# A change to a kernel

A Trainium2 kernel in raw Bass. Each change is traced through the code before it is run; then its result is given, and at the end why.

## The inputs

From the reference program:

~~~python
D_MODEL = 1024
BATCH = 1
SEQ = 512
DEPTH = 1
D_MIX = D_MODEL
GLA_WIDTH = D_MIX // 2
GLA_HEADS = 4
GLA_DV = GLA_WIDTH // GLA_HEADS
GLA_DK = GLA_DV // 2
GLA_KW = GLA_HEADS * GLA_DK
GLA_GATE_RANK = 16
GLA_TAU = 16.0
GLA_CHUNK = 64
ATT_WIDTH = D_MIX - GLA_WIDTH
ATT_HEADS = 8
ATT_HD = ATT_WIDTH // ATT_HEADS
ROT_DIM = ATT_HD // 4
ROPE_THETA = 500000.0
DILATED_PATTERNS = ((128, 1), (512, 4), (2048, 16))
ATT_BLOCK = 128
D_FF = 2816
EPS = 1e-6
IN_SIZES = (GLA_KW, GLA_KW, GLA_WIDTH, GLA_WIDTH, GLA_GATE_RANK, ATT_WIDTH, ATT_WIDTH, ATT_WIDTH)
D_IN = GLA_KW * 2 + GLA_WIDTH * 2 + GLA_GATE_RANK + ATT_WIDTH * 3
kernel_name = "hymba_gla_dilated_macaron_layer"
_drawn_inputs = setup_inputs
def setup_inputs(seed: int = 0) -> dict:
    key = jax.random.key(seed)
    ks = jax.random.split(key, 20)
    f32 = jnp.float32
    def nrm(k, shape, fan_in):
        return jax.random.normal(k, shape, f32) * (fan_in ** -0.5)
    def gain(k, shape):
        return 1.0 + 0.02 * jax.random.normal(k, shape, f32)
    x = jax.random.normal(ks[0], (BATCH, SEQ, D_MODEL), f32)
    positions = jnp.broadcast_to(jnp.arange(SEQ, dtype=jnp.int32)[None, :], (BATCH, SEQ))
    return {
        "x": x,
        "positions": positions,
        "ffn1_norm": gain(ks[1], (DEPTH, D_MODEL)),
        "ffn1_w1": nrm(ks[2], (DEPTH, D_MODEL, D_FF), D_MODEL),
        "ffn1_w3": nrm(ks[3], (DEPTH, D_MODEL, D_FF), D_MODEL),
        "ffn1_w2": nrm(ks[4], (DEPTH, D_FF, D_MODEL), D_FF),
        "mix_norm": gain(ks[5], (DEPTH, D_MODEL)),
        "w_in": nrm(ks[6], (DEPTH, D_MODEL, D_IN), D_MODEL),
        "gla_w_a2": nrm(ks[7], (DEPTH, GLA_GATE_RANK, GLA_KW), GLA_GATE_RANK),
        "gla_b_a": 0.01 * jax.random.normal(ks[8], (DEPTH, GLA_KW), f32),
        "gla_out_norm": gain(ks[9], (DEPTH, GLA_WIDTH)),
        "att_out_norm": gain(ks[10], (DEPTH, ATT_WIDTH)),
        "w_out": nrm(ks[11], (DEPTH, D_MIX, D_MODEL), D_MIX),
        "ffn2_norm": gain(ks[12], (DEPTH, D_MODEL)),
        "ffn2_w1": nrm(ks[13], (DEPTH, D_MODEL, D_FF), D_MODEL),
        "ffn2_w3": nrm(ks[14], (DEPTH, D_MODEL, D_FF), D_MODEL),
        "ffn2_w2": nrm(ks[15], (DEPTH, D_FF, D_MODEL), D_FF),
        "final_norm": gain(ks[16], (D_MODEL,)),
    }
def setup_inputs(seed=0):
    import zlib
    import numpy as np
    out = dict(_drawn_inputs(seed))
    spreads = {}
    factors = {'ffn1_norm': 4.655,
     'gla_b_a': 25.91,
     'gla_out_norm': 156.916,
     'att_out_norm': 87.273,
     'ffn2_norm': 25.359,
     'final_norm': 23.348}
    for name, (base, spread) in spreads.items():
        noise = np.random.default_rng([zlib.crc32(name.encode()), seed]).standard_normal(out[name].shape)
        drawn = base * np.exp(spread * noise) if base else spread * noise
        out[name] = __import__('jax').numpy.asarray(drawn.astype(out[name].dtype))
    for name, factor in factors.items():
        out[name] = (out[name] * factor).astype(out[name].dtype)
    return out
~~~

## The kernel

This version passes the check below. Parts that the changes do not touch are left out, as marked.

~~~python
import math
from contextlib import ExitStack
import numpy as np
import concourse.bass as bass
from concourse import mybir
F32 = mybir.dt.float32
F32R = mybir.dt.float32r
I32 = mybir.dt.int32
U32 = mybir.dt.uint32
ALU = mybir.AluOpType
ACT = mybir.ActivationFunctionType
P = 128
D = 1024
S = 512
KC = D // P
ST = S // P
# ... lines 17 to 19 left out
GLA_W, GLA_H, GLA_DV, GLA_DK, GLA_KW, GLA_RANK, CHUNK = 512, 4, 128, 64, 256, 16, 64
ATT_W, ATT_H, HD, ROT = 512, 8, 64, 16
NCH = S // CHUNK
EPS = 1e-6
# ... lines 24 to 26 left out
T_GQ, T_GK, T_GR, T_AQ, T_AK, T_GA = 0, 2, 4, 8, 9, 16
UP_W, A_W, V_W = 2 * D, 2 * D, 4 * S
# ... lines 29 to 32 left out
BANK_CREDIT = 4
WARM = 3
G_FFN1, G_MIX, G_FFN2, G_FINAL, G_GLA, G_ATT, G_BA = 0, 8, 16, 24, 32, 36, 40
N_GAINS = 42
C_ID, C_ONE, C_STRIP, C_TRI, C_SCAN, C_FREQ, C_SGN, C_EPS = 0, 128, 256, 768, 1280, 1792, 1793, 1794
N_CONST = 1795
# ... lines 39 to 47 stand in the diff
FAR = -1e30
def layer_program(nc, xT_in, positions, gains_in, up1, down1, w_proj, w_ga, w_v, w_a2, w_o, up2, down2,
                  const_in, outT):
    ctx = ExitStack()
    with ctx:
        def sb(name, shape, dt=F32, scope=ctx):
            return scope.enter_context(nc.sbuf_tensor(name, shape, dt))
        def sem(name):
            return ctx.enter_context(nc.semaphore(name))
# ... lines 57 to 64 left out
        projT = sb("projT", [P, 17, S], F32, mix_low)
# ... lines 66 to 71 left out
        cat_lo = sb("cat_lo", [P, GLA_H, S], F32R, cat_low)
        sb("over_cat_lo", [P, 17 - T_GR - GLA_H, S], F32, cat_low)
        cat_hi = sb("cat_hi", [P, GLA_H, S], F32R, cat_low)
# ... lines 75 to 77 left out
        h_hi = sb("h_hi", [P, KC, S], F32R)
        h_lo = sb("h_lo", [P, KC, S], F32R)
        w_hi = [sb(f"w_hi{j}", [P, UP_W], F32R) for j in range(2)]
        w_lo = [sb(f"w_lo{j}", [P, UP_W], F32R) for j in range(2)]
        x = sb("x", [P, KC, S])
        raw = [sb(f"raw{j}", [P, UP_W]) for j in range(2)]
        const = sb("const", [P, N_CONST])
        gains = sb("gains", [P, N_GAINS, 1])
        credit = sb("credit", [P, 1])
        wa2 = sb("wa2", [GLA_RANK, GLA_KW])
        rstd = sb("rstd", [P, S])
        rstd_tok = sb("rstd_tok", [P, ST])
        nrm = sb("nrm", [P, 3, ST])
# ... lines 91 to 95 left out
        ident = const[:, C_ID:C_ID + P]
        ones = const[:, C_ONE:C_ONE + P]
# ... lines 98 to 104 left out
        ffn_mem = {1: ffn_memory(1)}
        mix = ExitStack()
        v_att = sb("v_att", [P, ST, ATT_W], F32, mix)
        gt.append([gt1_0, sb("gt1_1", [P, S], F32, mix)])
        gt.append([sb(f"gt2_{p}", [P, S], F32, mix) for p in range(2)])
        negm = sb("negm", [P, 4 * ATT_H], F32, mix)
        den = sb("den", [P, 4 * ATT_H], F32, mix)
        rden = sb("rden", [P, 4 * ATT_H], F32, mix)
# ... lines 113 to 121 stand in the diff
        state = [sb(f"state{p}", [P, NCH, GLA_DV], F32, late) for p in range(2)]
# ... lines 123 to 128 stand in the diff
        early = ExitStack()
        sb("under_ffn1", [P, 2 * S], F32, early)
        pos_i = sb("pos_i", [P, S], I32, early)
# ... lines 132 to 135 left out
        ps = [ctx.enter_context(nc.psum_tensor(f"bank{b}", [P, S], F32)) for b in range(8)]
# ... lines 137 to 148 left out
        w_split = sem("w_split")
        tile_done = sem("tile_done")
        tile_out = sem("tile_out")
        v_half = sem("v_half")
        h_free = sem("h_free")
        h_round = sem("h_round")
        h_ready = sem("h_ready")
# ... lines 156 to 159 left out
        root_done = sem("root_done")
# ... lines 161 to 179 left out
        s_masked = sem("s_masked")
        exp_done = sem("exp_done")
        rden_done = sem("rden_done")
# ... lines 183 to 189 stand in the diff
        tail_done = sem("tail_done")
        et_done = sem("et_done")
# ... lines 192 to 201 stand in the diff
        gla_ln = sem("gla_ln")
        gla_rstd = sem("gla_rstd")
        gla_half = sem("gla_half")
        norm_diag_done = sem("norm_diag_done")
        rstd_wide = sem("rstd_wide")
        ag_done = sem("ag_done")
        ag_out = sem("ag_out")
# ... lines 209 to 215 stand in the diff
        block = ctx.enter_context(nc.Block())
        first_squares = [sumsq, square, rstd, ffn_mem[1][2], ffn_mem[1][3], rope_s, part, turn]
        FIRST_COLS = ((0, 2 * P), (2 * P, D))
# ... lines 219 to 221 left out
        def ffn_phases(u0, t0):
# ... lines 223 to 225 left out
                u0, t0 = u0 + b - a, t0 + 2 * (b - a)
                out.append(("down", u0, t0, KC, a))
                u0, t0 = u0 + KC, t0 + KC
# ... lines 229 to 234 stand in the diff
                    for kind, u0, _, n, a in ffn_phases(base, 0):
                        if u0 <= u < u0 + n:
                            return UP_W if kind == "up" else P * next(b - c for c, b in PARTS if c == a)
            return D if u == U_MIX else UP_W
        @block.sync
        def _(sp):
            def load(u, i, src):
                if not (isinstance(i, int) and u + 2 * i < 2):
                    sp.wait_ge(w_split, u - 1 + 2 * i)
                sp.dma_start(raw[u % 2][:, 0:src.shape[-1]], src).then_inc(w_in[u % 2], 16)
            def phase(u0, n, source):
                peeled = u0 == 0
                if peeled:
                    for j, (lo, hi) in enumerate(FIRST_COLS):
                        sp.dma_start(raw[0][:, lo:hi], source(0)[:, lo:hi]).then_inc(w_first[j], 16)
# ... lines 250 to 308 left out
        def _(act):
# ... lines 310 to 312 left out
            def split_next(u, i, tiles):
                if isinstance(i, int):
                    u, i = u + 2 * i, 0
                if u + 2 < N_UNITS:
                    act.wait_ge(tile_done, tiles)
                    split(u + 2, i, unit_size(u + 2))
            def round_h(layer, m, col):
                nc.scalar.activation(h_hi[:, m, :], x[:, m, :], ACT.Copy,
                                     scale=gains[:, col + m, :]).then_inc(h_round, 1)
# ... lines 322 to 392 left out
            for p in range(2):
                act.wait_ge(z_done, p + 1)
                nc.scalar.activation(gt[0][p][:], ps[5 - p][:], ACT.Identity,
                                     bias=gains[:, G_BA + p, :]).then_inc(z_out, 1)
# ... lines 397 to 427 left out
            def move_tile(n, w):
                t = T + 17 + 2 * n + w
                act.wait_ge(tile_done, t + 1)
                act.wait_ge(tile_out, BANK_CREDIT + t)
                nc.scalar.activation(projT[:, T_AQ + 2 * n + w, :], ps[w][:], ACT.Copy).then_inc(tile_out, 1)
            def square_gla(g):
                act.wait_ge(og_done, g + 1)
                nc.scalar.activation(o_gla[g][:], ps[4 + g][:], ACT.Copy).then_inc(og_copied, 1)
                nc.scalar.activation(sq_gla[g], ps[4 + g][:], ACT.Square).then_inc(og_squared, 1)
            square_gla(0)
            square_gla(1)
            move_tile(0, 0)
# ... lines 440 to 451 stand in the diff
                for e in range(2):
                    q = 2 * s + e
                    strip = probs[s % PROB_BUFS][e][:, 0:P * (s % 4 + 1)]
                    act.wait_ge(s_masked, q + 1)
                    nc.scalar.activation(strip, strip, ACT.Exp, bias=negm[:, q:q + 1], scale=-1.0,
                                         accum_out=den[:, q:q + 1]).then_inc(exp_done, 1)
            def move_probsT(s):
                width = P * (s % 4 + 1)
                for e in range(2):
# ... lines 461 to 517 stand in the diff
            act.wait_ge(sums_out, 5)
            nc.scalar.activation(nrm[:, 1, :], nrm[:, 0, :], ACT.Sqrt).then_inc(root_done, 1)
# ... lines 520 to 523 left out
        def _(dve):
            def split(u, i, size):
                dve.wait_ge(w_round, u + 1 + 2 * i)
                nc.vector.tensor_tensor(w_lo[u % 2][:, 0:size], raw[u % 2][:, 0:size],
                                        w_hi[u % 2][:, 0:size].bitcast(F32), ALU.subtract).then_inc(w_split, 1)
            def split_next(u, i):
                if isinstance(i, int):
                    u, i = u + 2 * i, 0
                if u + 2 < N_UNITS:
                    split(u + 2, i, unit_size(u + 2))
            def low_h(count, m, col):
                dve.wait_ge(h_round, count + 1)
                nc.vector.scalar_tensor_tensor(h_lo[:, m, :], x[:, m, :], gains[:, col + m, :],
                                               h_hi[:, m, :].bitcast(F32), ALU.mult, ALU.subtract).then_inc(h_ready, 1)
# ... lines 538 to 546 left out
            def reciprocal_root(root, n, out):
                dve.wait_ge(root_done, root + 1)
                nc.vector.reciprocal(out, out).then_inc(rstd_done, 1)
                dve.wait_ge(rstd_done, n + 1)
            def ffn(layer, base, tbase, g_hi, g_lo, gate, prod, norm_diag, next_gain):
                gb = FT * (layer // 2)
                for kind, u0, t0, n, a in ffn_phases(base, tbase):
                    def up(i, j, split_before=False):
# ... lines 555 to 566 left out
                        nc.vector.tensor_tensor(g_lo[:, f, :], prod[:], g_hi[:, f, :].bitcast(F32),
                                                ALU.subtract).then_inc(g_ready, 1)
                        dve.wait_ge(g_ready, gb + a + f + 1)
                    def down(i, j):
                        m = 2 * i + j
                        dve.wait_ge(tile_done, t0 + m + 1)
                        nc.vector.scalar_tensor_tensor(x[:, m, :], ps[4 + j][:], 0.5, x[:, m, :],
                                                       ALU.mult, ALU.add).then_inc(tile_out, 1)
                        if a:
                            if layer == 0:
                                low_h(8 + m, m, next_gain)
                            if not (layer == 2 and isinstance(i, int) and m == KC - 1):
                                add_square(layer + 1, m)
                        split_next(u0 + j, i)
# ... lines 581 to 587 stand in the diff
                        up(0, 0, True)
                        up(0, 1)
# ... lines 590 to 594 left out
            nc.vector.memset(credit[:], 0.0).then_inc(tile_out, BANK_CREDIT)
            nc.vector.memset(rope_c[:], 0.0).then_inc(warm_zero, 1)
            for m in range(KC):
                if m < 2:
                    lo, hi = FIRST_COLS[m]
                    dve.wait_ge(first_round, m + 1)
                    nc.vector.tensor_tensor(w_lo[0][:, lo:hi], raw[0][:, lo:hi], w_hi[0][:, lo:hi].bitcast(F32),
                                            ALU.subtract).then_inc(first_split, 1)
# ... lines 603 to 615 left out
            def chain(ins):
                steps[0] += 1
                ins.then_inc(dve_step, 1)
                dve.wait_ge(dve_step, steps[0])
# ... lines 620 to 623 left out
            U, T = U_MIX, T_MIX
# ... lines 625 to 637 left out
            def rotate(n):
# ... lines 639 to 644 left out
                half = ROT // 2
# ... lines 646 to 650 left out
            def rotated(n):
                t = T_AQ + n
                dve.wait_ge(rope_sin, n + 1)
                dve.wait_ge(rope_cos, n + 1)
                nc.vector.tensor_tensor(projT[:, t, :], projT[:, t, :], (square, sumsq)[n % 2][:],
                                        ALU.add).then_inc(rope_done, 1)
# ... lines 657 to 661 left out
            def mask_scores(s):
                width = P * (s % 4 + 1)
                for e in range(2):
                    q = 2 * s + e
                    dve.wait_ge(s_done, q + 1)
                    if s >= PROB_BUFS:
                        dve.wait_ge(pt_done, q - 2 * PROB_BUFS + 1)
                    nc.vector.tensor_tensor_reduce(out=probs[s % PROB_BUFS][e][:, 0:width], in0=ps[4 + e][:, 0:width],
# ... lines 670 to 686 stand in the diff
                nc.vector.tensor_tensor_scan(gt[1][p][:], const[:, C_SCAN:C_SCAN + S], gt[0][p][:], 0.0,
                                             ALU.mult, ALU.add).then_inc(b_done, 1)
            def gla_decay(p):
# ... lines 690 to 693 left out
                nc.vector.tensor_tensor(square[:].rearrange("p (c t) -> p c t", t=CHUNK),
                                        b[:, :, CHUNK - 1:CHUNK].broadcast_to([P, NCH, CHUNK]), b,
                                        ALU.subtract).then_inc(tail_done, 1)
            def gla_scale(p):
                dve.wait_ge(et_done, p + 1)
                nc.vector.tensor_tensor(gt[1][p][:], projT[:, T_GK + p, :], gt[1][p][:], ALU.mult).then_inc(gla_ready, 1)
                nc.vector.tensor_tensor(projT[:, T_GK + p, :], projT[:, T_GK + p, :], gt[2][p][:],
                                        ALU.mult).then_inc(gla_ready, 1)
# ... lines 702 to 707 left out
            def gla_states():
                dve.wait_ge(u_done, 2 * (NCH - 1))
                for c in range(NCH - 1):
                    for p in range(2):
                        u = ps[4 + 2 * p + c % 2][:, (c // 2) * P:(c // 2 + 1) * P]
                        if c == 0:
                            ins = nc.vector.tensor_copy(state[p][:, 1, :], u)
                        else:
                            dve.wait_ge(state_done, 2 * c + p - 1)
                            ins = nc.vector.scalar_tensor_tensor(
                                state[p][:, c + 1, :], state[p][:, c, :],
                                gt[0][p][:, c * CHUNK + CHUNK - 1:c * CHUNK + CHUNK], u, ALU.mult, ALU.add)
                        ins.then_inc(state_done, 1)
            def gla_head_norm(g):
                o = o_gla[g][:]
                dve.wait_ge(gla_rstd, g + 1)
                dve.wait_ge(og_copied, g + 1)
                nc.vector.tensor_tensor(o, o, sq_gla[g], ALU.mult).then_inc(gla_half, 1)
            def gla_gated_output(g):
                o = o_gla[g][:]
                dve.wait_ge(gla_half, g + 1)
                dve.wait_ge(gr_done, 4)
                nc.vector.scalar_tensor_tensor(o, o, gains[:, G_GLA + g, :], projT[:, T_GR + g, :],
# ... lines 731 to 738 stand in the diff
                chain(nc.vector.scalar_tensor_tensor(z, z, -0.5, v, ALU.mult, ALU.mult))
                chain(nc.vector.scalar_tensor_tensor(y, z, 1.5, y, ALU.add, ALU.mult))
            def narrow_norm(n, k, bank, width, diags):
                v, y = nrm[:, 0, :], nrm[:, 1, :]
                mean_square(n, ps[bank][:, 0:ST], width, v)
                reciprocal_root(k, n, y)
                refined_root()
# ... lines 746 to 764 stand in the diff
            project(1, T_GQ, T + 1)
            split_next(U + 1, 0)
            project(2, T_GK, T + 3)
            split_next(U + 2, 0)
# ... lines 769 to 777 left out
            nc.vector.scalar_tensor_tensor(rope_s[:], rope_s[:], const[:, C_SGN:C_SGN + 1], rstd[:],
                                           ALU.mult, ALU.mult).then_inc(rope_scaled, 1)
            nc.vector.tensor_tensor(rope_c[:], rope_c[:], rstd[:], ALU.mult).then_inc(rope_scaled, 1)
# ... lines 781 to 786 left out
            split_next(U + 5, 0)
            values_out(v_gla, (4, 5, 6, 7), T + 9)
            gla_scores_out(2, 0)
            gla_scores_out(3, 1)
            split_next(U + 6, 0)
            split_next(U + 7, 0)
            gla_states()
# ... lines 794 to 834 stand in the diff
            narrow_norm(4, 5, 7, D, ffn_mem[2][4])
            dve.wait_ge(rstd_wide, 1)
            for m in range(KC):
                nc.vector.scalar_tensor_tensor(x[:, m, :], x[:, m, :], gains[:, G_FINAL + m, :], ps[6][:],
                                               ALU.mult, ALU.mult).then_inc(fin_done, 1)
        @block.tensor
        def _(pe):
            def product(out, a_hi, a_lo, b_hi, b_lo, first, last):
                nc.tensor.matmul(out, a_hi, b_hi, start=first, stop=False)
                nc.tensor.matmul(out, a_hi, b_lo, start=False, stop=False)
                return nc.tensor.matmul(out, a_lo, b_hi, start=False, stop=last)
            def tile_of(slot, w, bank, order=range(KC), wait=None, base=0, hidden_g=None):
                m_hi, m_lo = hidden_g or (h_hi, h_lo)
                for pos, k in enumerate(order):
                    if wait is not None:
                        pe.wait_ge(wait, base + pos + 1)
                    col = (w * KC + k) * P if hidden_g is None else k * P
                    last = product(ps[bank][:], w_hi[slot][:, col:col + P], w_lo[slot][:, col:col + P],
                                   m_hi[:, k, :], m_lo[:, k, :], pos == 0, pos == len(order) - 1)
                last.then_inc(tile_done, 1)
            def channel_sums(n, bank, squares):
                nc.tensor.matmul(ps[bank][:], ones, squares, start=True, stop=True).then_inc(sums_done, 1)
            def ffn(layer, base, tbase, g_hi, g_lo, gate, prod, norm_diag):
                gb = FT * (layer // 2)
                for kind, u0, t0, n, a in ffn_phases(base, tbase):
                    def up(i, j, first=False):
                        pe.wait_ge(w_split, u0 + j + 1 + 2 * i)
                        for w in range(2):
# ... lines 863 to 869 stand in the diff
                                channel_sums(NORM[layer], 6, sumsq[:])
                    def first_unit():
                        for pos in range(KC + 1):
                            if pos < KC:
                                pe.wait_ge(first_round, min(pos // 2 + 1, 2))
                                pe.wait_ge(h_round, pos + 1)
                                nc.tensor.matmul(ps[0][:], w_hi[0][:, pos * P:pos * P + P], h_hi[:, pos, :],
                                                 start=pos == 0, stop=False)
                            if pos:
                                k = pos - 1
                                pe.wait_ge(first_split, min(k // 2 + 1, 2))
                                pe.wait_ge(h_ready, k + 1)
# ... lines 882 to 888 left out
                    def late_low(slot, w, bank, rounded, split):
                        rounded()
                        for k in range(KC):
                            col = (w * KC + k) * P
# ... lines 893 to 897 left out
                        for k in range(KC):
                            col = (w * KC + k) * P
# ... lines 900 to 999 left out
            def project_heads(n, w, half):
# ... lines 1001 to 1003 left out
                slot = (U + 9 + n) % 2
                for c in range(4 * half, 4 * half + 4):
                    col = (w * KC + c) * P
# ... lines 1007 to 1019 left out
            pe.wait_ge(tile_out, BANK_CREDIT + T + 9)
# ... lines 1021 to 1028 left out
            pe.wait_ge(gla_ready, 6)
            pe.wait_ge(ktail_out, 2)
            gla_scores(1, (0, 1))
# ... lines 1032 to 1042 stand in the diff
                    pe.wait_ge(rope_done, 2 * p + 2)
                if s:
                    pe.wait_ge(s_masked, 2 * s)
# ... lines 1046 to 1049 left out
                for c in range(pieces):
                    keys = slice(c * width, (c + 1) * width)
                    for e in range(2):
                        r = HD * e
                        last = nc.tensor.matmul(ps[4 + e][:, keys], projT[r:r + HD, T_AQ + 2 * p, i * P:(i + 1) * P],
                                                projT[r:r + HD, T_AK + 2 * p, keys], start=True, stop=True)
                        if c == pieces - 1:
                            last.then_inc(s_done, 1)
# ... lines 1058 to 1064 stand in the diff
                        pe.wait_ge(tile_out, BANK_CREDIT + T + 17)
                    for j in range(s % 4 + 1):
                        last = nc.tensor.transpose(ps[2 + e][:, j * P:(j + 1) * P],
                                                   probs[s % PROB_BUFS][e][:, j * P:(j + 1) * P], ident)
                    last.then_inc(pt_done, 1)
            def weigh_values(s):
# ... lines 1071 to 1154 stand in the diff
            for t in range(ST):
                tok = slice(t * P, (t + 1) * P)
# ... lines 1157 to 1163 stand in the diff
    c[:, C_ID:C_ID + P] = np.eye(P)
    c[:, C_ONE:C_ONE + P] = 1.0
    dist = (S - P + row)[:, None] - np.arange(S)[None, :]
# ... lines 1167 to 1169 left out
    c[:, C_TRI:C_TRI + S] = np.tile(tri, (1, ST))
# ... lines 1171 to 1180 left out
def kernel(x, positions, ffn1_norm, ffn1_w1, ffn1_w3, ffn1_w2, mix_norm, w_in, gla_w_a2, gla_b_a, gla_out_norm,
# ... lines 1182 to 1184 left out
    def col(v):
# ... lines 1186 to 1190 left out
    def pairs(b):
# ... lines 1192 to 1223 left out
~~~

## The check

Each version is built for the chip and then run in the instruction-level simulator with its race detector on. The run must end, and the outputs must be finite and agree with the reference within bounds. A version can fail by a data race, a semaphore race, a deadlock, NaN or inf, wrong values, a read of memory that it has not written, or a refusal by the build. The simulator fills memory that was never written with NaN and refuses most reads of bytes that still belong to an earlier tile.

## Change 1, to the kernel above

~~~diff
--- before.py
+++ after.py
@@ -39,9 +39,8 @@
 ATT_STEPS = 4 * ATT_H // 2
 PROB_BUFS = 3
 NORM = {0: 0, 2: 3}
-ROOT = {0: 0, 2: 4}
-OUT_BANKS = (0, 1, 6, 4)
-TURN_BANKS = (2, 3, 5, 7)
+GLA_BANKS = (0, 1, 4, 5)
+ATT_BANKS = (6, 2, 3, 7)
 MAGIC = 1.5 * 2.0 ** 23
 TWO_PI = (6.28125, 0.00193500518798828125, 2 * math.pi - 6.28125 - 0.00193500518798828125)
 SCORE_SCALE = HD ** -0.5
@@ -113,9 +112,8 @@
         late = ExitStack()
         probs = [[sb(f"probs{j}_{e}", [P, S], F32, late) for e in range(2)] for j in range(PROB_BUFS)]
         probsT = [[sb(f"probsT{j}_{e}", [P, S], F32, late) for e in range(2)] for j in range(2)]
-        o_tok = sb("o_tok", [P, ST, ATT_W], F32, late)
-        o_sq = sb("o_sq", [P, ST, 4], F32, late)
-        o_junk = sb("o_junk", [P, ST, P], F32, late)
+        o_hi = sb("o_hi", [P, 2, S], F32R, late)
+        o_lo = sb("o_lo", [P, 2, S], F32R, late)
         late.close()
         late = ExitStack()
         k_tok = [sb(f"k_tok{p}", [P, ST, P], F32, late) for p in range(2)]
@@ -123,6 +121,8 @@
         att_g = [sb(f"att_g{g}", [P, S], F32, late) for g in range(GLA_H)]
         late.close()
         mix.close()
+        sq_att = [projT[:, T_GQ + p, :] for p in range(4)]
+        out_part = [projT[:, T_AQ + j, :] for j in range(2)]
         o_gla = [gt[1][0], gt[1][1], gt[2][0], gt[2][1]]
         sq_gla = [projT[:, T_GK, :], projT[:, T_GK + 1, :], gt[0][0][:], gt[0][1][:]]
         ffn_mem[2] = ffn_memory(2)
@@ -183,7 +183,6 @@
         pt_done = sem("pt_done")
         pt_out = sem("pt_out")
         pv_done = sem("pv_done")
-        o_out = sem("o_out")
         dve_step = sem("dve_step")
         b_done = sem("b_done")
         eb_done = sem("eb_done")
@@ -192,10 +191,19 @@
         gla_ready = sem("gla_ready")
         ktail_done = sem("ktail_done")
         ktail_out = sem("ktail_out")
-        o_squared = sem("o_squared")
-        att_ms = sem("att_ms")
+        probs_scaled = sem("probs_scaled")
+        cat_round = sem("cat_round")
+        cat_ready = sem("cat_ready")
+        att_round = sem("att_round")
+        att_ready = sem("att_ready")
+        att_squared = sem("att_squared")
+        att_summed = sem("att_summed")
+        att_sums_done = sem("att_sums_done")
         att_ln = sem("att_ln")
-        att_turned = sem("att_turned")
+        att_rstd = sem("att_rstd")
+        gla_part_done = sem("gla_part_done")
+        gla_part_out = sem("gla_part_out")
+        att_part = sem("att_part")
         og_copied = sem("og_copied")
         og_squared = sem("og_squared")
         gla_sums_done = sem("gla_sums_done")
@@ -209,7 +217,6 @@
         u_done = sem("u_done")
         state_done = sem("state_done")
         og_done = sem("og_done")
-        att_scaled = sem("att_scaled")
         gla_scaled = sem("gla_scaled")
         fin_done = sem("fin_done")
         stored = sem("stored")
@@ -229,6 +236,8 @@
             return out
         def hidden(phase):
             return next(b - a for a, b in PARTS if a == phase[4])
+        def head_tiles(p):
+            return (o_hi[:, p, :], o_lo[:, p, :]) if p < 2 else (h_hi[:, 4 + p, :], h_lo[:, 4 + p, :])
         def unit_size(u):
             for base in (0, U_FFN2):
                 if base <= u < base + FFN_UNITS:
@@ -440,12 +449,11 @@
             move_tile(0, 1)
             square_gla(2)
             square_gla(3)
-            split_next(U + 9, 0, T + 19)
             for g in range(GLA_H):
                 act.wait_ge(gla_sums_done, g + 1)
                 nc.scalar.activation(sq_gla[g], ps[4 + g][:], ACT.Ln, bias=const[:, C_EPS:C_EPS + 1],
                                      scale=1.0 / GLA_DV).then_inc(gla_ln, 1)
-            for g in range(GLA_H):
+            def root_gla(g):
                 act.wait_ge(gla_ln, g + 1)
                 nc.scalar.activation(sq_gla[g], sq_gla[g], ACT.Exp, scale=-0.5).then_inc(gla_rstd, 1)
             def exp_scores(s):
@@ -461,57 +469,57 @@
                     q = 2 * s + e
                     act.wait_ge(pt_done, q + 1)
                     if s >= 2:
-                        act.wait_ge(pv_done, q - 3)
+                        act.wait_ge(pv_done, s - 1)
                     nc.scalar.activation(probsT[s % 2][e][:, 0:width], ps[2 + e][:, 0:width], ACT.Copy).then_inc(pt_out, 1)
-            def square_heads(p):
-                act.wait_ge(o_out, p + 1)
-                if p:
-                    act.wait_ge(o_squared, ST * p)
-                for t in range(ST):
-                    nc.scalar.activation(o_junk[:, t, :], o_tok[:, t, p * P:(p + 1) * P], ACT.Square,
-                                         accum_out=o_sq[:, t, p:p + 1]).then_inc(o_squared, 1)
             def high_concat(g):
                 act.wait_ge(gla_scaled, g + 1)
-                nc.scalar.activation(cat_hi[:, g, :], o_gla[g][:], ACT.Copy).then_inc(h_round, 1)
-            for k in range(ATT_STEPS + 1):
+                nc.scalar.activation(cat_hi[:, g, :], o_gla[g][:], ACT.Copy).then_inc(cat_round, 1)
+            def high_heads(p):
+                act.wait_ge(pv_done, 4 * p + 4)
+                nc.scalar.activation(head_tiles(p)[0], ps[6 + p % 2][:], ACT.Copy,
+                                     scale=gains[:, G_ATT + p, :]).then_inc(att_round, 1)
+                nc.scalar.activation(sq_att[p], ps[6 + p % 2][:], ACT.Square).then_inc(att_squared, 1)
+            for k in range(ATT_STEPS + 2):
                 n, turn_of = k // 4 + 1, k % 4
                 if turn_of % 2 == 0 and n < 4:
                     move_tile(n, turn_of // 2)
                 if k < ATT_STEPS:
                     exp_scores(k)
-                if k:
-                    move_probsT(k - 1)
+                if k == 0:
+                    root_gla(0)
+                    root_gla(1)
+                    split_next(U + 9, 0, T + 19)
+                if k == 1:
+                    root_gla(2)
+                    root_gla(3)
+                if k >= 2:
+                    move_probsT(k - 2)
                 if turn_of == 2 and n < 4:
                     split_next(U + 9 + n, 0, T + 19 + 2 * n)
-                if 4 <= k <= 7:
-                    high_concat(k - 4)
-                if k >= 8 and turn_of == 0:
-                    square_heads(k // 4 - 2)
-            square_heads(3)
-            act.wait_ge(att_ms, 1)
-            nc.scalar.activation(nrm[:, 1, :], nrm[:, 0, :], ACT.Ln).then_inc(att_ln, 1)
+                if k in (2, 4, 6, 8):
+                    high_concat(k // 2 - 1)
+                if turn_of == 3 and k >= 7:
+                    high_heads(k // 4 - 1)
+            nc.scalar.activation(credit[:], ones[:, 0:1], ACT.Ln)
+            high_heads(3)
+            act.wait_ge(att_sums_done, 1)
+            nc.scalar.activation(rstd[:], ps[7][:], ACT.Ln, bias=const[:, C_EPS:C_EPS + 1],
+                                 scale=1.0 / ATT_W).then_inc(att_ln, 1)
             act.wait_ge(att_ln, 1)
-            nc.scalar.activation(nrm[:, 1, :], nrm[:, 1, :], ACT.Exp, scale=-0.5).then_inc(root_done, 1)
-            for k in range(4):
-                act.wait_ge(att_turned, k + 1)
-                nc.scalar.activation(h_hi[:, 4 + k, :], ps[TURN_BANKS[k]][:], ACT.Copy,
-                                     scale=gains[:, G_ATT + k, :]).then_inc(h_round, 1)
+            nc.scalar.activation(rstd[:], rstd[:], ACT.Exp, scale=-0.5).then_inc(att_rstd, 1)
             UO, TO = U + 13, T + 25
             for n in range(3):
                 split_next(UO + n, 0, TO + 2 * n + 2)
                 for m in (2 * n, 2 * n + 1):
                     act.wait_ge(tile_out, BANK_CREDIT + TO + m + 1)
-                    if m < 4:
-                        round_h(2, m, G_FFN2)
+                    round_h(2, m, G_FFN2)
                     square_x(2, m)
             act.wait_ge(tile_out, BANK_CREDIT + TO + 7)
             square_x(2, 6)
-            for m in range(4, KC):
-                if m < KC - 1:
-                    act.wait_ge(h_free, m - 3)
-                else:
-                    act.wait_ge(tile_out, BANK_CREDIT + TO + 8)
-                round_h(2, m, G_FFN2)
+            act.wait_ge(h_free, 1)
+            round_h(2, 6, G_FFN2)
+            act.wait_ge(tile_out, BANK_CREDIT + TO + 8)
+            round_h(2, 7, G_FFN2)
             square_x(2, 7)
             split_next(UO + 3, 0, TO + 8)
             ffn(2, U_FFN2, T_FFN2, ffn_mem[2][0], ffn_mem[2][2], ffn_mem[2][3], None)
@@ -581,7 +589,7 @@
                     step = up if kind == "up" else down
                     if kind == "up" and a == 0:
                         mean_square(NORM[layer], ps[6][:], D, rstd[:])
-                        reciprocal_root(ROOT[layer], NORM[layer], rstd[:])
+                        reciprocal_root(NORM[layer], NORM[layer], rstd[:])
                         clear_sums()
                     peeled = u0 == 0
                     if peeled:
@@ -670,17 +678,25 @@
                                                    in1=const[:, C_STRIP + S - width:C_STRIP + S],
                                                    scale=-SCORE_SCALE, scalar=3e38, op0=ALU.add, op1=ALU.min,
                                                    accum_out=negm[:, q:q + 1]).then_inc(s_masked, 1)
-            def weigh_heads(p):
-                pair = slice(8 * p, 8 * p + 8)
-                dve.wait_ge(exp_done, 8 * p + 8)
+            def scale_probs(s):
+                pair = slice(2 * s, 2 * s + 2)
+                dve.wait_ge(exp_done, 2 * s + 2)
                 nc.vector.reciprocal(rden[:, pair], den[:, pair]).then_inc(rden_done, 1)
-                dve.wait_ge(rden_done, p + 1)
-                dve.wait_ge(pv_done, 8 * p + 8)
-                nc.vector.tensor_tensor(
-                    o_tok[:, :, p * P:(p + 1) * P].rearrange("p t (e d) -> p t e d", d=HD),
-                    ps[6 + p % 2][:].rearrange("p (t e d) -> p t e d", e=2, d=HD),
-                    rden[:, pair].rearrange("p (t e d) -> p t e d", e=2, d=1).broadcast_to([P, ST, 2, HD]),
-                    ALU.mult).then_inc(o_out, 1)
+                dve.wait_ge(rden_done, s + 1)
+                for e in range(2):
+                    strip = probs[s % PROB_BUFS][e][:, 0:P * (s % 4 + 1)]
+                    nc.vector.tensor_scalar(strip, strip, rden[:, 2 * s + e:2 * s + e + 1], None,
+                                            ALU.mult).then_inc(probs_scaled, 1)
+            def low_heads(p):
+                dve.wait_ge(att_round, p + 1)
+                high, low = head_tiles(p)
+                nc.vector.scalar_tensor_tensor(low, ps[6 + p % 2][:], gains[:, G_ATT + p, :], high.bitcast(F32),
+                                               ALU.mult, ALU.subtract).then_inc(att_ready, 1)
+            def add_heads(p):
+                dve.wait_ge(att_squared, p + 1)
+                if p > 1:
+                    dve.wait_ge(att_summed, p - 1)
+                nc.vector.tensor_tensor(sq_att[0], sq_att[0], sq_att[p], ALU.add).then_inc(att_summed, 1)
             def gla_cumsum(p):
                 dve.wait_ge(log_done, p + 1)
                 chain(nc.vector.scalar_tensor_tensor(gt[0][p][:], gt[0][p][:], 0.0, gt[1][p][:], ALU.min, ALU.subtract))
@@ -731,8 +747,8 @@
                                                ALU.mult, ALU.mult).then_inc(gla_scaled, 1)
             def low_concat(g, low, tile, high):
                 dve.wait_ge(gla_scaled, g + 1)
-                dve.wait_ge(h_round, 16 + g + 1)
-                nc.vector.tensor_tensor(low, tile, high.bitcast(F32), ALU.subtract).then_inc(h_ready, 1)
+                dve.wait_ge(cat_round, g + 1)
+                nc.vector.tensor_tensor(low, tile, high.bitcast(F32), ALU.subtract).then_inc(cat_ready, 1)
             def refined_root():
                 v, y, z = nrm[:, 0, :], nrm[:, 1, :], nrm[:, 2, :]
                 chain(nc.vector.tensor_tensor(z, y, y, ALU.mult))
@@ -746,19 +762,6 @@
                 for t in range(ST):
                     last = nc.vector.tensor_scalar(diags[:, t, :], ident, y[:, t:t + 1], None, ALU.mult)
                     last.then_inc(norm_diag_done, 1)
-            def att_norm():
-                dve.wait_ge(o_squared, 4 * ST)
-                chain(nc.vector.tensor_reduce(nrm[:, 2, :], o_sq[:], mybir.AxisListType.X, ALU.add))
-                nc.vector.tensor_scalar(nrm[:, 0, :], nrm[:, 2, :], 1.0 / ATT_W, EPS, ALU.mult, ALU.add).then_inc(att_ms, 1)
-                dve.wait_ge(root_done, 4)
-                refined_root()
-                for t in range(ST):
-                    nc.vector.tensor_scalar(o_tok[:, t, :], o_tok[:, t, :], nrm[:, 1, t:t + 1], None,
-                                            ALU.mult).then_inc(att_scaled, 1)
-            def low_heads(k):
-                dve.wait_ge(h_round, 16 + 4 + k + 1)
-                nc.vector.scalar_tensor_tensor(h_lo[:, 4 + k, :], ps[TURN_BANKS[k]][:], gains[:, G_ATT + k, :],
-                                               h_hi[:, 4 + k, :].bitcast(F32), ALU.mult, ALU.subtract).then_inc(h_ready, 1)
             for g in range(GLA_H):
                 nc.vector.memset(att_g[g][:], 0.0).then_inc(dve_step, 1)
             steps[0] += GLA_H
@@ -794,41 +797,63 @@
             values_out(v_att, (2, 3, 0, 1), T + 13)
             split_next(U + 8, 0)
             rotate_pair(0)
-            split_next(U + 9, 0)
-            for k in range(ATT_STEPS):
+            for k in range(ATT_STEPS + 1):
                 n, turn_of = k // 4 + 1, k % 4
-                mask_scores(k)
-                if turn_of % 2 == 0 and n < 4:
+                rotates = turn_of % 2 == 0 and n < 4
+                if k < ATT_STEPS:
+                    mask_scores(k)
+                if rotates:
                     rotate(2 * n + turn_of // 2)
+                if k:
+                    scale_probs(k - 1)
+                if rotates:
+                    rotated(2 * n + turn_of // 2)
+                if k == 0:
+                    split_next(U + 9, 0)
                 if turn_of == 2 and n < 4:
                     split_next(U + 9 + n, 0)
-                if 1 <= k <= 4:
-                    gla_head_norm(k - 1)
-                    gla_gated_output(k - 1)
-                if 5 <= k <= 8:
-                    low_concat(k - 5, cat_lo[:, k - 5, :], o_gla[k - 5][:], cat_hi[:, k - 5, :])
-                if k >= 7 and turn_of == 3:
-                    weigh_heads(k // 4 - 1)
-                if turn_of % 2 == 0 and n < 4:
-                    rotated(2 * n + turn_of // 2)
-            weigh_heads(3)
-            att_norm()
-            for k in range(4):
-                low_heads(k)
+                if k % 2 and k < 8:
+                    gla_head_norm(k // 2)
+                    gla_gated_output(k // 2)
+                if k % 2 and 3 <= k <= 9:
+                    g = k // 2 - 1
+                    low_concat(g, cat_lo[:, g, :], o_gla[g][:], cat_hi[:, g, :])
+                if turn_of == 3 and k >= 7:
+                    low_heads(k // 4 - 1)
+                if turn_of == 0 and k >= 12:
+                    add_heads(k // 4 - 2)
+            def add_gla(m):
+                dve.wait_ge(gla_part_done, m + 1)
+                nc.vector.tensor_tensor(x[:, m, :], x[:, m, :], ps[GLA_BANKS[m % 4]][:], ALU.add).then_inc(gla_part_out, 1)
+            add_gla(0)
+            add_gla(1)
+            low_heads(3)
+            add_heads(3)
+            add_gla(2)
+            add_gla(3)
             clear_sums()
             UO, TO = U + 13, T + 25
             for m in range(KC):
-                if 1 <= m <= 4:
-                    low_h(24 + m - 1, m - 1, G_FFN2)
                 if m == KC - 1:
-                    for k in range(4, KC - 1):
-                        low_h(24 + k, k, G_FFN2)
+                    low_h(16 + 6, 6, G_FFN2)
+                if m >= 4:
+                    add_gla(m)
+                if m == 0:
+                    dve.wait_ge(att_rstd, 1)
                 dve.wait_ge(tile_done, TO + m + 1)
-                nc.vector.tensor_tensor(x[:, m, :], x[:, m, :], ps[OUT_BANKS[m % 4]][:], ALU.add).then_inc(tile_out, 1)
+                if m >= 2:
+                    dve.wait_ge(tile_out, BANK_CREDIT + TO + m - 1)
+                nc.vector.tensor_tensor(out_part[m % 2], ps[ATT_BANKS[m % 4]][:], rstd[:], ALU.mult).then_inc(att_part, 1)
+                dve.wait_ge(gla_part_out, m + 1)
+                dve.wait_ge(att_part, m + 1)
+                nc.vector.tensor_tensor(x[:, m, :], x[:, m, :], out_part[m % 2], ALU.add).then_inc(tile_out, 1)
                 if m == KC - 1:
-                    low_h(24 + m, m, G_FFN2)
+                    dve.wait_ge(tile_out, BANK_CREDIT + TO + KC)
+                    low_h(16 + m, m, G_FFN2)
                 if m % 2 and m < KC - 1:
                     split_next(UO + m // 2, 0)
+                if 1 <= m <= 6:
+                    low_h(16 + m - 1, m - 1, G_FFN2)
                 add_square(2, m)
             split_next(UO + 3, 0)
             ffn(2, U_FFN2, T_FFN2, *ffn_mem[2], None)
@@ -863,7 +888,7 @@
                             t = t0 + 4 * i + 2 * j + w
                             pe.wait_ge(tile_out, t + BANK_CREDIT - 3)
                             tile_of((u0 + j) % 2, w, 2 * j + w, wait=h_ready if first and w == 0 else None,
-                                    base=12 * layer)
+                                    base=8 * layer)
                             if first and w == 0 and layer:
                                 pe.wait_ge(sq_added, 9 * layer)
                                 pe.wait_ge(tile_out, BANK_CREDIT + t0)
@@ -1032,11 +1057,18 @@
             project_values(7, 0, (2, 3, 0, 1), lambda t: pe.wait_ge(ag_out, t + 1))
             gla_adds()
             project_values(8, 1, (2, 3, 0, 1), None)
+            def gla_sums(g):
+                pe.wait_ge(og_squared, g + 1)
+                nc.tensor.matmul(ps[4 + g][:], ones, sq_gla[g], start=True, stop=True).then_inc(gla_sums_done, 1)
             gla_output(0)
             project(9, T + 17, T + 16)
             gla_output(1)
+            gla_sums(0)
+            gla_sums(1)
             project_heads(1, 0, 0)
             project_heads(1, 0, 1)
+            gla_sums(2)
+            gla_sums(3)
             def scores(s):
                 p, i = s // 4, s % 4
                 if i == 0:
@@ -1058,7 +1090,7 @@
             def transpose_probs(s):
                 for e in range(2):
                     q = 2 * s + e
-                    pe.wait_ge(exp_done, q + 1)
+                    pe.wait_ge(probs_scaled, q + 1)
                     if s:
                         pe.wait_ge(pt_out, q - 1)
                     else:
@@ -1071,84 +1103,85 @@
                 p, i = s // 4, s % 4
                 if i == 0:
                     if p >= 2:
-                        pe.wait_ge(o_out, p - 1)
+                        pe.wait_ge(att_ready, p - 1)
+                        pe.wait_ge(att_squared, p - 1)
                     else:
                         pe.wait_ge(gla_ln, 4)
-                for e in range(2):
-                    h = 2 * p + e
-                    pe.wait_ge(pt_out, 2 * s + e + 1)
-                    out = ps[6 + p % 2][:, (2 * i + e) * HD:(2 * i + e + 1) * HD]
-                    for j in range(i + 1):
-                        last = nc.tensor.matmul(out, probsT[s % 2][e][:, j * P:(j + 1) * P],
-                                                v_att[:, j, h * HD:(h + 1) * HD], start=j == 0, stop=j == i)
-                    last.then_inc(pv_done, 1)
+                pe.wait_ge(pt_out, 2 * s + 2)
+                for j in range(i + 1):
+                    for e in range(2):
+                        h = 2 * p + e
+                        last = nc.tensor.matmul(ps[6 + p % 2][HD * e:HD * (e + 1), i * P:(i + 1) * P],
+                                                v_att[:, j, h * HD:(h + 1) * HD], probsT[s % 2][e][:, j * P:(j + 1) * P],
+                                                start=j == 0, stop=j == i, skip_group_check=True)
+                last.then_inc(pv_done, 1)
             UO, TO = U + 13, T + 25
-            def chunk(m, k, hi, lo, first, last):
+            def chunk(m, k, bank, hi, lo, first, last):
                 w, slot = m % 2, (UO + m // 2) % 2
                 col = (w * KC + k) * P
-                return product(ps[OUT_BANKS[m % 4]][:], w_hi[slot][:, col:col + P], w_lo[slot][:, col:col + P],
-                               hi, lo, first, last)
-            def out_first_half(m, half):
+                return product(ps[bank][:], w_hi[slot][:, col:col + P], w_lo[slot][:, col:col + P], hi, lo, first, last)
+            def gla_part(m, half):
                 if half == 0:
                     pe.wait_ge(w_split, UO + m // 2 + 1)
                     if m < 2:
                         pe.wait_ge(tile_out, BANK_CREDIT + T + 23 + m + 1)
-                    elif m == 2:
-                        pe.wait_ge(o_out, 3)
+                    elif m < 4:
+                        pe.wait_ge(s_masked, 2 * ATT_STEPS + m - 3)
                     else:
-                        pe.wait_ge(s_masked, 2 * ATT_STEPS - 1)
+                        pe.wait_ge(gla_part_out, m - 3)
                 for k in (2 * half, 2 * half + 1):
                     if m == 0:
-                        pe.wait_ge(h_ready, 16 + k + 1)
-                    chunk(m, k, cat_hi[:, k, :], cat_lo[:, k, :], k == 0, False)
-            def out_rest(m, chunks):
-                for k in chunks:
+                        pe.wait_ge(cat_ready, k + 1)
+                    ins = chunk(m, k, GLA_BANKS[m % 4], cat_hi[:, k, :], cat_lo[:, k, :], k == 0, k == 3)
+                if half:
+                    ins.then_inc(gla_part_done, 1)
+            def heads_part(m, pairs):
+                if m >= 4 and pairs[0] == 0:
+                    pe.wait_ge(att_part, m - 3)
+                for p in pairs:
                     if m == 0:
-                        pe.wait_ge(h_ready, 16 + k + 1)
-                    hi, lo = (cat_hi[:, k, :], cat_lo[:, k, :]) if k < 4 else (h_hi[:, k, :], h_lo[:, k, :])
-                    ins = chunk(m, k, hi, lo, k == 0, k == KC - 1)
-                    if m == KC - 1 and 4 <= k < KC - 1:
+                        pe.wait_ge(att_ready, p + 1)
+                    hi, lo = head_tiles(p)
+                    ins = chunk(m, 4 + p, ATT_BANKS[m % 4], hi, lo, p == 0, p == 3)
+                    if m == KC - 1 and p == 2:
                         ins.then_inc(h_free, 1)
-                ins.then_inc(tile_done, 1)
-            for g in range(GLA_H):
-                pe.wait_ge(og_squared, g + 1)
-                nc.tensor.matmul(ps[4 + g][:], ones, sq_gla[g], start=True, stop=True).then_inc(gla_sums_done, 1)
-            for k in range(ATT_STEPS + 2):
+                if pairs[-1] == 3:
+                    ins.then_inc(tile_done, 1)
+            for k in range(ATT_STEPS + 3):
                 if k < ATT_STEPS:
                     scores(k)
                 if k < 10:
                     n, part_of = (k + 2) // 4 + 1, (k + 2) % 4
                     project_heads(n, part_of // 2, part_of % 2)
                 if 10 <= k <= 12:
-                    out_first_half((k - 10) // 2, (k - 10) % 2)
-                if 1 <= k <= ATT_STEPS:
-                    transpose_probs(k - 1)
-                if k >= 2:
-                    weigh_values(k - 2)
-            def spread(n, bank, diags):
-                pe.wait_ge(norm_diag_done, ST * (n + 1))
-                for t in range(ST):
-                    last = nc.tensor.matmul(ps[bank][:, t * P:(t + 1) * P], ones, diags[:, t, :], start=True, stop=True)
-                last.then_inc(rstd_wide, 1)
-            out_first_half(1, 1)
-            for m in (2, 3):
-                out_first_half(m, 0)
-                out_first_half(m, 1)
+                    gla_part((k - 10) // 2, (k - 10) % 2)
+                if k == ATT_STEPS:
+                    gla_part(1, 1)
+                    gla_part(2, 0)
+                if k == ATT_STEPS + 1:
+                    gla_part(2, 1)
+                    gla_part(3, 0)
+                if k == ATT_STEPS + 2:
+                    gla_part(3, 1)
+                if 2 <= k < ATT_STEPS + 2:
+                    transpose_probs(k - 2)
+                if k >= 3:
+                    weigh_values(k - 3)
+            pe.wait_ge(att_squared, 3)
+            heads_part(0, (0, 1, 2))
+            heads_part(0, (3,))
+            pe.wait_ge(att_squared, 4)
+            pe.wait_ge(att_summed, 3)
+            nc.tensor.matmul(ps[7][:], ones, sq_att[0], start=True, stop=True).then_inc(att_sums_done, 1)
             pe.wait_ge(pt_out, 2 * ATT_STEPS)
-            pe.wait_ge(s_masked, 2 * ATT_STEPS)
-            pe.wait_ge(o_out, 4)
-            for t in range(ST):
-                pe.wait_ge(att_scaled, t + 1)
-                for k in range(4):
-                    last = nc.tensor.transpose(ps[TURN_BANKS[k]][:, t * P:(t + 1) * P], o_tok[:, t, k * P:(k + 1) * P], ident)
-                    if t == ST - 1:
-                        last.then_inc(att_turned, 1)
-            for m in range(4):
-                out_rest(m, range(4, KC))
+            heads_part(1, range(4))
+            heads_part(2, range(4))
+            pe.wait_ge(att_ln, 1)
+            heads_part(3, range(4))
             for m in range(4, KC):
-                pe.wait_ge(w_split, UO + m // 2 + 1)
-                pe.wait_ge(tile_out, BANK_CREDIT + TO + m - 3)
-                out_rest(m, range(KC))
+                gla_part(m, 0)
+                gla_part(m, 1)
+                heads_part(m, range(4))
             ffn(2, U_FFN2, T_FFN2, *ffn_mem[2])
             pe.wait_ge(sq_added, 9 * 2 + KC)
             pe.wait_ge(sq_done, 8 * 3)
@@ -1157,7 +1190,10 @@
                 nc.tensor.matmul(ps[7][:, t:t + 1], sumsq[:, tok], ones[:, 0:1], start=True, stop=False)
                 last = nc.tensor.matmul(ps[7][:, t:t + 1], square[:, tok], ones[:, 0:1], start=False, stop=True)
             last.then_inc(sums_done, 1)
-            spread(0, 6, ffn_mem[2][4])
+            pe.wait_ge(norm_diag_done, ST)
+            for t in range(ST):
+                last = nc.tensor.matmul(ps[6][:, t * P:(t + 1) * P], ones, ffn_mem[2][4][:, t, :], start=True, stop=True)
+            last.then_inc(rstd_wide, 1)
 def _constants():
     c = np.zeros((P, N_CONST), np.float32)
     row = np.arange(P)
~~~

### Trace

1. The hunks in order.
 - Constants: `ROOT`, `OUT_BANKS` and `TURN_BANKS` go; `GLA_BANKS` (0,1,4,5) and `ATT_BANKS` (6,2,3,7) come.
 - SBUF: `o_tok`, `o_sq`, `o_junk` are replaced by `o_hi`, `o_lo`. `sq_att` views projT tiles 0..3 and `out_part` views tiles 8, 9.
 - Semaphores: `cat_*`, `att_*`, `gla_part_*` and `probs_scaled` come; `o_out`, `o_squared`, `att_ms`, `att_turned`, `att_scaled` go.
 - ACT: `root_gla`, `high_heads`, a loop of 18 trips, and a wide Ln/Exp into `rstd`, which increments `att_rstd`.
 - DVE: `ROOT[layer]` becomes `NORM[layer]`; `scale_probs`, `low_heads`, `add_heads`, `add_gla` come; `att_norm` goes.
 - PE: `base=8*layer`, `gla_sums`, channel-major `weigh_values`, and an output product split into `gla_part` and `heads_part`; `spread` is inlined.

2. SBUF. The old three took 8192 + 64 + 2048 bytes per partition. `o_hi` and `o_lo` take 4096 each, so the scope shrinks. `out_part` lies on the first query/key pair, which is dead once the last scores are done.

3. Do the scores, probabilities and transposes pass in order? At DVE k=3, `mask_scores(3)` needs `pt_done` 1 and 2. These come from PE k=2, `transpose_probs(0)`, which needs `probs_scaled` 2 from DVE k=1. `move_probsT(2)` at ACT k=4 waits `pv_done` 1, from PE k=3. At the last trip, `scale_probs(15)` at DVE k=16 feeds PE k=17, ACT k=17 moves the strips, and PE k=18 weighs them. No cycle appears.

4. Is `weigh_values` right? The output is `ps[6 + p % 2][HD*e:HD*(e+1), ...]`, with stationary v [128 keys, 64] and moving probsT [128 keys, 128 queries], giving [64, 128]. Heads e=0 and e=1 occupy quadrants 0-1 and 2-3. The Trainium skill's PSUM page says a first matmul clears written-bits only in its bank and the quadrants written, so the interleaved groups do not clear each other. Across i the columns are disjoint and each earlier group is closed.

5. Readers of banks 6 and 7. ACT runs Copy (`att_round`), then Square (`att_squared`), on `ps[6 + p % 2]`. DVE `low_heads` waits only `att_round`, so it may read the bank while Square reads it. The bytes see no write, so data order is safe. The PSUM page does count two engines reading one bank and quadrant at once as a collision. Whether this check reports read against read is not shown, so it stays a possible finding.

6. Can PE overwrite bank 6 early in `heads_part(0, (0,1,2))`? It waits `att_squared` 3, but p=0 waits only `att_ready` 1, while `low_heads(2)` gives 3. Before it, PE `transpose_probs(15)` waited `probs_scaled` 32. That DVE work follows `low_heads(2)` (k=15) in the queue, and the skill calls VectorE strict FIFO; a semaphore round trip on `rden_done` also lies between. For p=2, PE itself waits `att_ready` 3. An early overwrite is not indicated.

7. Bank 7. The sum matmul waits `att_squared` 4 and `att_summed` 3. `add_heads(3)` stands after `low_heads(3)`, and `heads_part(0,(3,))` waited `att_ready` 4. `heads_part(3)` then waits `att_ln` 1, after ACT's only read of the sum.

8. Output loop. For m=0, `add_gla(0)` has run, DVE waits `att_rstd`, multiplies bank 6 by `rstd`, and adds. For m=4, PE waits `gla_part_out` 1 and `att_part` 1, both available. For m=7, `low_h(22, 6)` waits `h_round` 23. That needs `round_h(2,6)`, behind `h_free` from `heads_part(7)` at p=2, whose own wait is `att_part` 4, behind the `gla_part_out` 4 of `gla_part(7, 0)`. That closes.

9. Counts of `h_round` and `h_ready`. The concat and head work moved to their own semaphores. Layer 2 therefore starts at 16, and `base=8*layer` is 16, as is `low_h(16 + ...)`. They agree.

10. Count of `root_done`. The removed ACT line `nc.scalar.activation(nrm[:, 1, :], nrm[:, 1, :], ACT.Exp, scale=-0.5).then_inc(root_done, 1)` was one increment. Its old wait was `dve.wait_ge(root_done, 4)`, so three came before it. Layer 2 used `ROOT[2]` = 4, a wait for 5; now `NORM[2]` = 3 gives a wait for 4, which matches the lost increment. What of the last norm?

11. Line 835 is outside every hunk: `narrow_norm(4, 5, 7, D, ffn_mem[2][4])`. In it, `reciprocal_root(k, n, y)` has k=5, so `dve.wait_ge(root_done, root + 1)` asks for 6. The last increment is ACT's single `ACT.Sqrt` into `nrm[:, 1, :]` after `sums_out` 5. Formerly that was the sixth: three, the attention root, layer 2, final. Could a hidden line supply a spare? With a spare, the old wait for 6 could have been met before the final Sqrt, leaving the reciprocal unordered against its own input, and the old version passed. So the old total was 6 and the new total is 5.

12. Does anything release DVE there? `att_rstd` is a different semaphore, and no new line increments `root_done`. DVE waits for ever before `refined_root`, so `norm_diag_done` never reaches 4. PE halts at `pe.wait_ge(norm_diag_done, ST)`, and `fin_done` and the output stores never come.

13. Weighing. The missing sixth `root_done` holds on every schedule. The shared read of banks 6 and 7 is met earlier in time but depends on timing and on whether reads alone are flagged. The forecast is a hang in the final norm, with a bank conflict as the lesser alternative.

Verdict before the run: it deadlocks (chance of passing: 4 in 100).

### Result

The version failed with a data race.

~~~text
PsumBankConflict: PSUM bank conflict (core 0): DVE READ(bank6) and the earlier Activation READ(bank6) both use PSUM bank 6, partitions 0-31, and nothing orders them: the earlier instruction is Activation instruction #211 and engine DVE is only synchronized with Activation instructions through #210.
Prior Instruction I-986 : ACT Activation out=[dt.float32@projT_set:[[8704, 128], [1, 512]]] in=[dt.float32@bank6_set:[[512, 128], [1, 512]], 0, 1, 0] func=ActivationFunctionType.Square  update:S[att_squared]++1
Current Instruction I-2113 : DVE TensorScalarPtr wait:S[att_round]>=1 out=[dt.float32r@o_lo_set:[[1024, 128], [1, 512]]] in=[dt.float32@bank6_set:[[512, 128], [1, 512]], dt.float32@gains_set+36:[[42, 128], [1, 1]], dt.float32@o_hi_set:[[1024, 128], [1, 512]]] op0=AluOpType.mult reverse0=False op1=AluOpType.subtract reverse1=False apply_transpose=False is_tensor_scalar_addr=False is_scalar_tensor_tensor=True is_tensor_tensor_scan=False negate_second_output=False  update:S[att_ready]++1
~~~

## Trying a fix

Step 5 found it: I-986 is the `att_squared` Square (#211) on bank 6, I-2113 the read in `low_heads(0)`, ordered only through #210, the Copy. `low_heads` must also wait `att_squared`. Steps 10 and 11 hold too: `narrow_norm` needs root index 4.

~~~diff
--- before.py
+++ after.py
@@ -690,4 +690,5 @@
             def low_heads(p):
                 dve.wait_ge(att_round, p + 1)
+                dve.wait_ge(att_squared, p + 1)
                 high, low = head_tiles(p)
                 nc.vector.scalar_tensor_tensor(low, ps[6 + p % 2][:], gains[:, G_ATT + p, :], high.bitcast(F32),
@@ -858,5 +859,5 @@
             split_next(UO + 3, 0)
             ffn(2, U_FFN2, T_FFN2, *ffn_mem[2], None)
-            narrow_norm(4, 5, 7, D, ffn_mem[2][4])
+            narrow_norm(4, 4, 7, D, ffn_mem[2][4])
             dve.wait_ge(rstd_wide, 1)
             for m in range(KC):
~~~

The added wait puts every `low_heads(p)` after ACT's last read of its bank. It adds no cycle, because `high_heads(p)` issues the Square directly after the Copy. The final norm now waits for `root_done` 5, the last increment that exists, so the hang of step 12 should go too. The remaining risk is a fault further on, in the split output product or its tile reuse, which the first stop hid. A pass is more likely than not. Chance of passing: 77 in 100.

The patched version passed the check.

The pass confirms that the two edits together suffice in the simulator; the patched version was not run on a chip. The first edit cures the conflict and gives up the overlap of Square with `low_heads`; a wait on `att_ready` before Square would also do. The `narrow_norm` hunk was not tested alone. "ACT's last read of its bank" is true only of the values of that head pair: ACT reads bank 6 again for p=2 and bank 7 again for p=3, after PE has written them anew, and `ps[7][:], ACT.Ln` follows for p=3, ordered through `att_sums_done`.

## Why change 1 failed

By the Trainium skill's PSUM page, two engines must not use one bank and quadrant at once, reads against reads included. Before change 1 the heads were squared from `o_tok` in SBUF, so of the two engines only DVE, in `weigh_heads`, read the weighed heads in banks 6 and 7. The page measured ScalarE-read with VectorE-read raising the error on 20 of 20 overlapping executes, and colliding readers mostly getting wrong data, so a run on a chip could end with the error and wrong values.

The trace in hindsight. Step 5 reached the exact pair and then set it aside: "The bytes see no write, so data order is safe." The PSUM page it cited contradicts this, since colliding reads mostly return wrong data. Its remark "Whether this check reports read against read is not shown" was true of the printed check; the result now shows that it does report them.

Step 13 then ranked the hang first as holding on every schedule and called the conflict timing-dependent. The missing order is equally certain, because no wait covers Square whatever the timing. It is also met at p=0, during the attention loop, long before the final norm.

Steps 10 to 12 hold, though not every line that may increment `root_done` is printed. The patched version, with `narrow_norm(4, 4, 7, D, ffn_mem[2][4])`, waits for 5; it ended without a race, which fits a total of 5. No run showed the hang itself, since the first run stopped before the final norm.

To carry over. When a change lets ScalarE and VectorE both read one PSUM bank in the same quadrant, check that a wait covers the last read of one engine before the other starts, since reads against reads collide too. Rank such a missing order by where it is first met, ahead of a later hang.
